# A change to a kernel

A Trainium2 kernel in Tile. Each change is traced through the code before it is run; then its result is given, and at the end why.

## The inputs

From the reference program:

~~~python
D_MODEL = 2048
BATCH = 1
SEQ = 256
DEPTH = 1
NSA_HEADS = 8
NSA_KV_HEADS = 2
NSA_GROUP = NSA_HEADS // NSA_KV_HEADS
HEAD_DIM = 128
NSA_DIM = NSA_HEADS * HEAD_DIM
NSA_KV_DIM = NSA_KV_HEADS * HEAD_DIM
CMP_BLOCK = 32
CMP_STRIDE = 16
SEL_BLOCK = 64
SEL_TOPK = 16
WINDOW = 512
WIN_Q_BLOCK = 128
SEL_Q_BLOCK = 64
ROPE_THETA = 10000.0
FORCE_SCORE = 1e9
DN_HEADS = 8
DN_HEAD_DIM = 128
DN_DIM = DN_HEADS * DN_HEAD_DIM
DN_CHUNK = 64
CONV_K = 4
D_FF = -(-(8 * D_MODEL) // (3 * 256)) * 256
NORM_EPS = 1e-6
NEG_INF = -1e30
IN_SPLITS = (NSA_DIM, 6 * NSA_KV_DIM, 3 * NSA_HEADS, 3 * DN_DIM, DN_DIM, DN_HEADS, DN_HEADS, 2 * D_MODEL)
N_IN = sum(IN_SPLITS)
kernel_name = 'hybrid_nsa_gdn_block'
_drawn_inputs = setup_inputs
def setup_inputs(seed: int = 0) -> dict:
    key = jax.random.key(seed)
    ks = jax.random.split(key, 24)
    def nrm(k, shape, fan_in):
        return jax.random.normal(k, shape, jnp.float32) * fan_in ** -0.5
    def gain(k, shape):
        return 1.0 + 0.02 * jax.random.normal(k, shape, jnp.float32)
    dt = jnp.exp(jax.random.uniform(ks[5], (DEPTH, DN_HEADS), jnp.float32, math.log(1e-3), math.log(1e-1)))
    return {
        'x': jax.random.normal(ks[0], (BATCH, SEQ, D_MODEL), jnp.float32),
        'norm1_w': gain(ks[1], (DEPTH, D_MODEL)),
        'w_in': nrm(ks[2], (DEPTH, D_MODEL, N_IN), D_MODEL),
        'conv_w': nrm(ks[3], (DEPTH, CONV_K, 1, 3 * DN_DIM), CONV_K),
        'a_log': jnp.log(jax.random.uniform(ks[4], (DEPTH, DN_HEADS), jnp.float32, 1.0, 16.0)),
        'dt_bias': dt + jnp.log(-jnp.expm1(-dt)),
        'dn_norm_w': gain(ks[6], (DEPTH, DN_HEAD_DIM)),
        'cmp_pe_k': 0.02 * jax.random.normal(ks[7], (DEPTH, CMP_BLOCK, HEAD_DIM), jnp.float32),
        'cmp_w1_k': nrm(ks[8], (DEPTH, CMP_BLOCK * HEAD_DIM, HEAD_DIM), CMP_BLOCK * HEAD_DIM),
        'cmp_w2_k': nrm(ks[9], (DEPTH, HEAD_DIM, HEAD_DIM), HEAD_DIM),
        'cmp_pe_v': 0.02 * jax.random.normal(ks[10], (DEPTH, CMP_BLOCK, HEAD_DIM), jnp.float32),
        'cmp_w1_v': nrm(ks[11], (DEPTH, CMP_BLOCK * HEAD_DIM, HEAD_DIM), CMP_BLOCK * HEAD_DIM),
        'cmp_w2_v': nrm(ks[12], (DEPTH, HEAD_DIM, HEAD_DIM), HEAD_DIM),
        'w_up_nsa': nrm(ks[13], (DEPTH, NSA_DIM, D_MODEL), NSA_DIM),
        'w_up_dn': nrm(ks[14], (DEPTH, DN_DIM, D_MODEL), DN_DIM),
        'w_o': nrm(ks[15], (DEPTH, D_MODEL, D_MODEL), D_MODEL),
        'norm2_w': gain(ks[16], (DEPTH, D_MODEL)),
        'w_ffn_gate': nrm(ks[17], (DEPTH, D_MODEL, D_FF), D_MODEL),
        'w_ffn_up': nrm(ks[18], (DEPTH, D_MODEL, D_FF), D_MODEL),
        'w_ffn_down': nrm(ks[19], (DEPTH, D_FF, D_MODEL), D_FF),
        'norm_f_w': gain(ks[20], (D_MODEL,)),
    }
def setup_inputs(seed=0):
    import zlib
    import numpy as np
    out = dict(_drawn_inputs(seed))
    spreads = {}
    factors = {'norm1_w': 4.38,
     'dn_norm_w': 8.0,
     'cmp_pe_k': 64.0,
     'cmp_pe_v': 64.0,
     'norm2_w': 13.811,
     'norm_f_w': 8.253}
    for name, (base, spread) in spreads.items():
        noise = np.random.default_rng([zlib.crc32(name.encode()), seed]).standard_normal(out[name].shape)
        drawn = base * np.exp(spread * noise) if base else spread * noise
        out[name] = __import__('jax').numpy.asarray(drawn.astype(out[name].dtype))
    for name, factor in factors.items():
        out[name] = (out[name] * factor).astype(out[name].dtype)
    return out
~~~

## The kernel

This version passes the check below. Parts that the changes do not touch are left out, as marked.

~~~python
import math
from contextlib import ExitStack
import concourse.bass as bass
import concourse.tile as tile
from concourse import mybir
F32 = mybir.dt.float32
F32R = mybir.dt.float32r
I32 = mybir.dt.int32
AF = mybir.ActivationFunctionType
OP = mybir.AluOpType
AX = mybir.AxisListType
P = 128
D = 2048
S = 256
# ... lines 15 to 20 stand in the diff
NEG = -1e30
SCALE = 128 ** -0.5
ZAB_W = [354, 354, 356]
CONSTS = [("ident", 128), ("utri", 128), ("offmask", 128), ("cm", 128), ("sel", 60), ("cmpm", 30),
          ("anyv", 2), ("rc", 256), ("rs", 256)]
SMALLS = [("cw", 96), ("n2", 16), ("pek", 32), ("pev", 32), ("w2k", 128), ("w2v", 128),
          ("dnw", 128), ("alog", 8), ("dtb", 8)]
def offsets(table):
    o, d = 0, {}
    for n, w in table:
        d[n] = (o, w)
        o += w
    return d, o
class Arena:
    def __init__(self):
        self.segs = {}
    def add(self, name, t, n):
        self.segs[name] = (t, [(0, n)])
    def idle(self, name, n):
        return self.segs[name][1] == [(0, n)]
    def drop(self, name, n):
        t, free = self.segs.pop(name)
        assert free == [(0, n)], (name, free)
    def alloc(self, shape, segs="m", p=P):
        n = math.prod(shape)
        n = (n + 7) // 8 * 8
        for s in segs:
            if s not in self.segs:
                continue
            t, free = self.segs[s]
            for i, (o, m) in enumerate(free):
                if m >= n:
                    free[i:i + 1] = [(o + n, m - n)] if m > n else []
                    return Buf(self, s, o, n, t[:p, o:o + math.prod(shape)], shape)
        raise MemoryError(f"arena: {shape} {n}: {[(k, v[1]) for k, v in self.segs.items()]}")
class Buf:
    def __init__(self, arena, seg, o, n, ap, shape):
        self.arena, self.seg, self.o, self.n = arena, seg, o, n
        if len(shape) == 2:
            ap = ap.rearrange("p (a b) -> p a b", b=shape[1])
        elif len(shape) == 3:
            ap = ap.rearrange("p (a b c) -> p a b c", b=shape[1], c=shape[2])
# ... lines 63 to 65 left out
    def free(self):
        f = self.arena.segs[self.seg][1]
        f.append((self.o, self.n))
# ... lines 69 to 75 left out
class Kern:
# ... lines 77 to 80 left out
    def nm(self, s):
        self.uid += 1
        return f"{s}{self.uid}"
    def add(self, gen, lane=0):
        self.lanes[lane].append(gen)
    def pump(self):
        for q in self.lanes:
            while q:
                try:
                    next(q[0])
                    break
                except StopIteration:
                    q.pop(0)
    def drain(self):
        while any(self.lanes):
            self.pump()
    def load(self, src, w, nk=4, parts=None):
        nc = self.nc
        raw = self.wp.tile([P, 2048], F32, tag="raw", bufs=3, name=self.nm("raw"))
        rv = raw[:, :nk * w].rearrange("p (k n) -> p k n", n=w)
        if parts:
            for i, (k0, k1) in enumerate(parts):
                self.on_load(k0, k1)
                (nc.scalar if i < 2 else nc.sync).dma_start(rv[:, k0:k1, :], src[:, k0:k1, :])
        else:
            nc.sync.dma_start(rv, src)
        return rv
    def split_one(self, rv, w, h, ahead):
        nc = self.nc
        hi = self.wp.tile([P, 1024], F32R, tag="hi", bufs=self.NH, name=self.nm("hi"))
        lo = self.wp.tile([P, 1088], F32R, tag="lo", bufs=self.NH, name=self.nm("lo"))
        hv = hi[:, :2 * w].rearrange("p (k n) -> p k n", n=w)
        lv = lo[:, :2 * w].rearrange("p (k n) -> p k n", n=w)
        with self.tc.high_priority(offset=self.HP):
            for k in range(2):
                self.pin(nc.scalar.activation(hv[:, k, :], rv[:, 2 * h + k, :], AF.Copy))
                ahead(2 * h + k)
                self.pin(nc.vector.tensor_tensor(lv[:, k, :], rv[:, 2 * h + k, :], hv[:, k, :].bitcast(F32), op=OP.subtract))
        return hv, lv
    def split(self, rv, w, h, o=0):
        nc = self.nc
        m = rv.shape[1] // 2
        hi = self.wp.tile([P, 1024], F32R, tag="hi", bufs=self.NH, name=self.nm("hi"))
        lo = self.wp.tile([P, 1088], F32R, tag="lo", bufs=self.NH, name=self.nm("lo"))
        hv = hi[:, :m * w].rearrange("p (k n) -> p k n", n=w)
        lv = lo[:, o:o + m * w].rearrange("p (k n) -> p k n", n=w)
        with self.tc.high_priority(offset=self.HP):
            nc.scalar.activation(hv, rv[:, m * h:m * h + m, :], AF.Copy)
            nc.vector.tensor_tensor(lv, rv[:, m * h:m * h + m, :], hv.bitcast(F32), op=OP.subtract)
        return hv, lv
    def group(self, srcs, acts, w=512, t_outer=False):
        if t_outer:
            ps = [self.aux("mm")[:], self.aux("mm")[:]]
        else:
            bank = self.pmain.tile([P, 2, 512], F32, tag="mm", name=self.nm("mm"))
            ps = [bank[:, t, :] for t in range(2)]
        n = len(srcs)
        tail = []
        for c, src in enumerate(srcs):
            rv = self.load(src, w)
            for h in range(2):
                hv, lv = self.split(rv, w, h)
                parts = []
                for k in range(2):
                    i = c * 4 + h * 2 + k
                    parts.append((w, acts(i), hv, lv, k, i == 0, i == 4 * n - 1))
                if t_outer and 2 * c + h >= 2 * n - 3:
                    tail += parts
                else:
                    for part in parts:
                        for t in range(2):
                            self.nat_mm(ps[t], t, *part)
                self.pump()
        for t in range(2):
            for part in tail:
                self.nat_mm(ps[t], t, *part)
        return ps
    def pair(self, srcs, acts, ws, first):
        bank = self.pmain.tile([P, 2, 512], F32, tag="mm", name=self.nm("mm"))
        ps = [[self.aux("mm")[:], self.aux("mm")[:]], [bank[:, t, :] for t in range(2)]]
        n = len(srcs[0])
        for c in range(n):
            for g in range(2):
                w, lead = ws[g], c == 0 and g == 0
                rv = self.load(srcs[g][c], w, parts=[(0, 1), (1, 2), (2, 4)] if lead else None)
                if g == (c == 0) and c + 1 < n:
                    first.load(c + 1)
                for h in range(2):
                    if lead:
                        hv, lv = self.split_one(rv, w, h, first.prep0)
                    else:
                        if g == 0:
                            first.prep(c, h)
                        hv, lv = self.split(rv, w, h)
                    for k in range(2):
                        i = c * 4 + h * 2 + k
                        for t in range(2):
                            self.nat_mm(ps[g][t], t, w, acts(i), hv, lv, k, i == 0, i == 4 * n - 1)
                    self.pump()
        return ps
    def group_t(self, srcs, acts, out=None):
        nc = self.nc
        ps = self.pmain.tile([P, 2, 512], F32, tag="mm", name=self.nm("mm"))[:, :, 0:256]
        n = len(srcs)
        for c, src in enumerate(srcs):
            rv = self.load(src, 256, nk=8)
            for h in range(2):
                hv, lv = self.split(rv, 256, h, 16 * self.nudge)
                self.nudge = False
                for p in range(3):
                    for k in range(4):
                        a = acts(c * 8 + h * 4 + k)
                        for f in range(2):
                            nc.tensor.matmul(ps[:, f], (hv, hv, lv)[p][:, k, f * P:f * P + P], a[:, p % 2, :],
                                             start=c + h + p + k == 0, stop=c == n - 1 and h + p + k == 6,
                                             skip_group_check=True)
                self.pump()
        if out is None:
            return ps
        nc.scalar.activation(out, ps, AF.Copy)
        return out
    def four(self, pool, tag, name, room, o):
        t = pool.tile([P, 4 * 2048 + room], F32R, tag=tag, name=name)
        return [t[:, o + 2048 * i:o + 2048 * (i + 1)].rearrange("p (l k n) -> p l k n", l=2, k=4) for i in range(4)]
    def hilo(self, out, v):
        self.hilo2(out[:, 0], out[:, 1], v)
    def hilo2(self, hi, lo, v):
        self.pin(self.nc.scalar.activation(hi, v, AF.Copy))
        self.nc.vector.tensor_tensor(lo, v, hi.bitcast(F32), op=OP.subtract)
    def nat_mm(self, ps, t, w, a, hv, lv, k, begin, last):
        nc = self.nc
        o = ps[:, :w]
        sl = slice(t * P, (t + 1) * P)
        nc.tensor.matmul(o, a[:, 0, sl], hv[:, k, :], start=begin, stop=False)
        nc.tensor.matmul(o, a[:, 0, sl], lv[:, k, :], start=False, stop=False)
        nc.tensor.matmul(o, a[:, 1, sl], hv[:, k, :], start=False, stop=last)
    def small(self, shape, name, dt=F32, bufs=None):
        kw = {} if bufs is None else dict(tag=name, bufs=bufs)
        tl = self.sp.tile([P] + list(shape), dt, name=self.nm(name), **kw)
        return tl
    def rsqrt(self, v, shape, tag):
        nc = self.nc
        y = self.small(shape, tag + "_y", bufs=2)
        u = self.small(shape, tag + "_u", bufs=2)
        nc.vector.tensor_scalar(y[:].bitcast(I32), v.bitcast(I32), -0.5, float(0x5F3759DF), op0=OP.mult, op1=OP.add)
        for _ in range(3):
# ... lines 227 to 230 left out
    def pin(self, ins):
        return self.tc.keep_in_program_order(ins)
    def aux(self, name="aux"):
        return self.paux.tile([P, 512], F32, tag="aux", bufs=3, name=self.nm(name))
    @staticmethod
    def v4(bank, b=128):
        return bank[:, :].rearrange("p (a b) -> p a b", b=b)
    def bc(self, col, n):
        a = col.shape[1]
        return col.unsqueeze(2).to_broadcast([P, a, n])
    def dn_small(self, ab):
        nc, V = self.nc, self.nc.vector
# ... lines 243 to 245 left out
        T = lambda n: self.small(sh, n)
        x, ax, e, den, s, z, q, r, g = [T("dn" + c) for c in "xaedszqrg"]
        eb = T("eb")
        nc.scalar.activation(eb[:], b, AF.Exp, scale=-1.0)
        V.tensor_scalar(eb[:], eb[:], 1.0, None, op0=OP.add)
        self.beta = T("beta")
        V.reciprocal(self.beta[:], eb[:])
        nega = self.small([8], "nega")
# ... lines 254 to 256 left out
        nc.scalar.activation(e[:], ax[:], AF.Exp, scale=-1.0)
        V.tensor_scalar(den[:], e[:], 2.0, None, op0=OP.add)
        V.reciprocal(den[:], den[:])
# ... lines 260 to 269 left out
        for _ in range(5):
            yield
        bank = self.aux("gcb")
        self.pin(nc.tensor.matmul(bank[:, :16], self.cs["utri"], g[:].rearrange("p a b -> p (a b)"), start=True, stop=True))
# ... lines 274 to 276 left out
        gbank = self.aux("gcT")
        nc.tensor.matmul(gbank[:16, :128], g[:].rearrange("p a b -> p (a b)"), self.cs["utri"], start=True, stop=True)
# ... lines 279 to 286 left out
        self.kd = self.small([8], "kd")
        self.brk = T("brk")
        yield
        for _ in range(3):
# ... lines 291 to 299 left out
        for _ in range(6):
            yield
        order = [(t, hg) for t in range(2) for hg in range(2)]
# ... lines 303 to 321 left out
        V = self.nc.vector
# ... lines 323 to 328 left out
        nc, V = self.nc, self.nc.vector
# ... lines 330 to 342 left out
        nc, V = self.nc, self.nc.vector
# ... lines 344 to 371 left out
        for _ in range(3):
# ... lines 373 to 385 left out
    def solve(self):
        nc, V = self.nc, self.nc.vector
# ... lines 388 to 391 left out
        bank = self.aux("bT")
# ... lines 393 to 396 left out
        for blk in range(4):
# ... lines 398 to 404 left out
        for b in range(4):
            sl = slice(32 * b, 32 * b + 32)
            nc.gpsimd.dma_start(scr[b].rearrange("h j i -> j h i"), self.MT[sl, :, sl])
        nc.gpsimd.dma_start(Lb[:64], scr[:].rearrange("b h j i -> (b h) j i"))
        self.D = ar.alloc([16, 128], "wm")
# ... lines 410 to 430 left out
        for b, sl in enumerate(diag):
            nc.gpsimd.dma_start(self.D[sl, :, sl], scrT[16 * b:16 * b + 16].rearrange("h i c -> i h c"))
        for _ in range(2):
# ... lines 434 to 436 left out
        for b, sl in enumerate(diag):
# ... lines 438 to 441 left out
        for _ in range(6):
            yield
    def prep_v(self, pre, cT, hg):
        nc, V = self.nc, self.nc.vector
        yield from self.conv_taps(pre, cT, 16 + hg * 4)
        for _ in range(2):
# ... lines 448 to 461 left out
        nc, V = self.nc, self.nc.vector
# ... lines 463 to 479 left out
        for _ in range(3):
# ... lines 481 to 490 left out
        for _ in range(2):
            yield
    def dn_main(self):
        nc, V = self.nc, self.nc.vector
# ... lines 495 to 537 left out
        def mm(lhs, rhs, name):
# ... lines 539 to 545 left out
        vn, St, o, tmp = {}, {}, {}, {}
# ... lines 547 to 610 left out
        nc, V = self.nc, self.nc.vector
# ... lines 612 to 626 left out
        nc, V = self.nc, self.nc.vector
        hs = slice(hg * 4, hg * 4 + 4)
        bank = self.aux("oT")
# ... lines 630 to 637 left out
        nc.scalar.activation(oh, bv, AF.Copy, scale=self.dnwc[:])
        V.scalar_tensor_tensor(ol, bv, self.dnwc[:], oh.bitcast(F32), op0=OP.mult, op1=OP.subtract)
        o.free()
    def rope(self, x):
        V = self.nc.vector
        t = self.ar.alloc([2, 256], "my")
        lo, hi = slice(0, 64), slice(64, 128)
        c, s = (self.cs[n].unsqueeze(1).to_broadcast([P, 2, 256]) for n in ("rc", "rs"))
        self.pin(V.tensor_tensor(t[lo], x[hi], s[hi], op=OP.mult))
        self.pin(V.tensor_tensor(t[hi], x[lo], s[lo], op=OP.mult))
        yield
        self.pin(V.tensor_tensor(x.ap, x.ap, c, op=OP.mult))
        self.pin(V.tensor_tensor(x.ap, x.ap, t.ap, op=OP.add))
        t.free()
        yield
    def nsa_kv(self):
        nc, V = self.nc, self.nc.vector
# ... lines 655 to 658 left out
        zt = self.xy.tile([P, ZW], F32R, tag="z", name="zkh")
# ... lines 660 to 685 left out
        for kind in range(2):
            bank = self.paux.tile([P, 512], F32, tag="acc", bufs=1, name=self.nm("hid"))
            for u in range(2):
                rv = self.load(self.t["w1"][kind * 2 + u], 512)
                for h in range(2):
                    hv, lv = self.split(rv, 512, h)
                    for k in range(2):
                        for q in range(2):
                            p = u * 8 + h * 4 + k * 2 + q
                            lhs = KH[:, kind, p:p + 67 * 16 + 1:16]
                            cs = slice(q * 256, q * 256 + 256)
# ... lines 697 to 719 left out
            if kind == 0:
                nc.tensor.matmul(bank[:, :30], self.sm["w2k"], y[:], start=True, stop=True)
                bv = bank[:, :30].rearrange("p (h c) -> p h c", h=2)
                hi, lo = zk[:, 0, :, 256:271], zk[:, 1, :, 256:271]
# ... lines 724 to 736 left out
    def nsa_q(self):
        nc, V = self.nc, self.nc.vector
# ... lines 739 to 792 left out
        def cmp_softmax(t, kvh):
            s = sc[t, kvh]
            sv = s[:, :, 0:15]
# ... lines 796 to 804 left out
            hi = pw[:, :, 0:64].rearrange("p j (a n) -> p j a n", a=2)[:, :, :, 0:15]
# ... lines 806 to 814 left out
        def transp(t, h, s):
            nb = t + 1
            bank = self.aux("pt")
            bv = self.v4(bank)
            for br in range(2):
                for kb in range(nb):
                    nc.tensor.transpose(bv[:, br * nb + kb, :], s[:, br, kb * P:(kb + 1) * P], self.cs["ident"])
            pt = ar.alloc([2 * nb, 128])
            nc.scalar.activation(pt.ap, bv[:, 0:2 * nb, :], AF.Copy)
            s.free()
            return pt
        def values(t, h, pt):
            kvh, nb, j = h // 4, t + 1, h % 4
            if j == 0:
                self.ob = self.paux.tile([P, 512], F32, tag="acc", bufs=1, name=self.nm("oacc"))
# ... lines 830 to 836 left out
        def cmp_values(t, kvh):
            ov = self.v4(self.ob)
            nc.tensor.matmul(self.ob[:], self.vcs[:96, kvh * 128:kvh * 128 + 128], self.pT[kvh][:96], start=False, stop=True, skip_group_check=True)
            if self.onsa is None:
                self.ar.drop("x", 4096)
                self.onsa = self.xy.tile([P, XW[0]], F32R, tag="x", name="onsa")[:, 48:].rearrange("p (l k n) -> p l k n", l=2, k=8)
            oh = self.onsa[:, 0, kvh * 4:kvh * 4 + 4, t * P:(t + 1) * P]
            ol = self.onsa[:, 1, kvh * 4:kvh * 4 + 4, t * P:(t + 1) * P]
            nc.scalar.activation(oh, ov, AF.Copy)
            V.tensor_tensor(ol, ov, oh.bitcast(F32), op=OP.subtract)
        heads = [(t, h) for t in range(2) for h in range(8)]
        ss, pts = {}, {}
        for i in range(len(heads) + 5):
# ... lines 850 to 868 left out
            for _ in range(2):
# ... lines 870 to 872 left out
    def build(self):
        ctx, tc, nc, t = self.ctx, self.tc, self.nc, self.t
        V = nc.vector
        self.NH = 3
        self.nudge = False
        self.HP = 600
        self.wp = ctx.enter_context(tc.tile_pool(name="wp", bufs=3))
        self.cp = ctx.enter_context(tc.tile_pool(name="cp", bufs=1))
        self.sp = ctx.enter_context(tc.tile_pool(name="sp", bufs=1))
        self.hp = ctx.enter_context(tc.tile_pool(name="hp", bufs=1))
        self.xy = ctx.enter_context(tc.tile_pool(name="xy", bufs=1))
        self.dram = ctx.enter_context(tc.tile_pool(name="dram", bufs=1, space=bass.MemoryType.DRAM))
        self.pmain = ctx.enter_context(tc.tile_pool(name="pmain", bufs=2, space=bass.MemoryType.PSUM))
        self.paux = ctx.enter_context(tc.tile_pool(name="paux", bufs=1, space=bass.MemoryType.PSUM))
# ... lines 887 to 890 left out
        self.cs = {n: ct[:, o:o + w] for n, (o, w) in co.items()}
# ... lines 892 to 895 left out
        nc.scalar.activation(warm[:], self.ones[:], AF.Copy)
        n1 = self.cp.tile([P, 16], F32, name="n1t")
        nc.sync.dma_start(n1[:], t["n1"])
        idle = self.aux("idle")
        for _ in range(9):
            self.pin(nc.tensor.matmul(idle[:, :128], self.ones[:, 0:1].to_broadcast([P, P]), self.ones[:, 1:2].to_broadcast([P, P]), start=True, stop=True))
        actx = ExitStack()
        MAIN = 12288
        ap_ = actx.enter_context(tc.tile_pool(name="arena", bufs=1))
        self.ar = Arena()
        main = ap_.tile([P, MAIN], F32, name="main")
        xs = self.xy.tile([P, XW[0]], F32, tag="x", name="xs")
        ys = self.xy.tile([P, XW[1]], F32, tag="y", name="ys")
        self.ar.add("m", main, MAIN)
        self.ar.add("x", xs, 4096)
        self.ar.add("y", ys, 4096)
        zs_ = self.xy.tile([P, ZW], F32, tag="z", name="zsg")
        ws_ = self.xy.tile([P, 4096], F32, tag="w", name="wsg")
        self.ar.add("z", zs_, ZW)
# ... lines 915 to 918 left out
        self.cq = self.small([2, 8], "cq")
# ... lines 920 to 922 left out
        hh = self.four(self.hp, "a", "hh", 16, 0)
        class First:
            def load(_, c):
                if c:
                    nc.sync.dma_start(xT[:, 4 * c:4 * c + 4, :], t["xT"][:, 4 * c:4 * c + 4, :])
            def part(_, k0, k1):
                nc.sync.dma_start(xT[:, k0:k1, :], t["xT"][:, k0:k1, :])
            def prep0(_, k):
                nw, hi, lo = n1[:, k:k + 1], hh[0][:, 0, k, :], hh[0][:, 1, k, :]
                self.pin(V.tensor_scalar(hi, xT[:, k, :], nw, None, op0=OP.mult))
                self.pin(V.scalar_tensor_tensor(lo, xT[:, k, :], nw, hi.bitcast(F32), op0=OP.mult, op1=OP.subtract))
            def prep(_, c, h):
                with tc.high_priority(offset=self.HP):
                    for k in (2 * h, 2 * h + 1):
                        kt = 4 * c + k
                        nw = n1[:, kt:kt + 1]
                        nc.scalar.activation(hh[c][:, 0, k, :], xT[:, kt, :], AF.Copy, scale=nw)
                        V.scalar_tensor_tensor(hh[c][:, 1, k, :], xT[:, kt, :], nw, hh[c][:, 0, k, :].bitcast(F32), op0=OP.mult, op1=OP.subtract)
        first = First()
        self.on_load = first.part
        hact = lambda k: hh[k // 4][:, :, k % 4, :]
        def norm_factor(ss, name):
            v = self.small([2], name + "v")
            V.tensor_scalar(v[:], ss, 1.0 / D, EPS, op0=OP.mult, op1=OP.add)
            r = self.rsqrt(v[:], [2], name)
            return r
        def row_bcast(r, name):
            bank = self.aux(name)
            for tt in range(2):
                self.pin(nc.tensor.matmul(bank[:, tt * P:(tt + 1) * P], r[:, tt:tt + 1].to_broadcast([P, P]), self.cs["ident"], start=True, stop=True))
# ... lines 953 to 956 left out
        ab = self.small([2, 16], "ab")
        self.gat = self.small([2, 24], "gat")
        rstd1 = self.small([2], "rstd1")
        def evac_zab(g, ps):
# ... lines 961 to 963 left out
            for tt in range(2):
                if g == 0:
                    V.tensor_scalar(ab[:, tt, :], ps[tt][:, 0:16], rstd1[:, tt:tt + 1], None, op0=OP.mult)
                    V.tensor_scalar(self.gat[:, tt, :], ps[tt][:, 16:40], rstd1[:, tt:tt + 1], None, op0=OP.mult)
                nc.scalar.activation(self.zs[:, tt, z0:z0 + w - o], ps[tt][:, o:w], AF.Silu, scale=rstd1[:, tt:tt + 1])
        def squares():
            for c in range(4):
                for _ in range(3):
                    yield
                if c == 2:
                    self.pin(nc.sync.dma_start(ct[:], t["consts"]))
                    self.pin(nc.sync.dma_start(st[:], t["smalls"]))
                self.pin(nc.scalar.activation(sq[:, c], xT[:, 4 * c:4 * c + 4, :], AF.Square))
                if c:
                    V.tensor_tensor(sq[:, 0], sq[:, 0], sq[:, c], op=OP.add)
        def rms1(ps):
            s1 = sq[:, 1, 0, :]
            V.tensor_reduce(s1, sq[:, 0].rearrange("p k n -> p n k"), axis=AX.X, op=OP.add)
            bank = self.aux("ssx")
            for tt in range(2):
                self.pin(nc.tensor.matmul(bank[:, tt:tt + 1], s1[:, tt * P:(tt + 1) * P], self.ones[:, 0:1], start=True, stop=True))
# ... lines 985 to 988 left out
            evac_zab(0, ps[0])
            yield
            evac_zab(1, ps[1])
# ... lines 992 to 996 left out
        ps = self.pair(zab[:2], hact, ZAB_W, first)
        self.add(rms1(ps))
        ps = self.group(zab[2], hact, ZAB_W[2])
        evac_zab(2, ps)
# ... lines 1001 to 1012 left out
        for n in ("rc", "rs"):
            V.tensor_tensor(self.cs[n], self.cs[n], self.R[:], op=OP.mult)
# ... lines 1015 to 1020 left out
        ps = self.group([t["nsav"][c] for c in range(4)], hact)
        self.vn = [self.ar.alloc([512]) for _ in range(2)]
        for tt in range(2):
            nc.scalar.activation(self.vn[tt].ap, ps[tt], AF.Copy, scale=rstd1[:, tt:tt + 1])
# ... lines 1025 to 1028 left out
        for g in range(16):
# ... lines 1030 to 1032 left out
            mg.append(m)
        self.drain()
        dact = lambda k: self.odn[:, :, k, :]
        nact = lambda k: self.onsa[:, :, k, :]
        for g in range(8):
            for m in (mg[g], mg[8 + g]):
                self.pin(nc.scalar.activation(m.ap, m.ap, AF.Sigmoid))
# ... lines 1040 to 1042 left out
        xa = self.four(self.hp, "a", "xa", 16, 16)
        xh = lambda g: xa[g // 2][:, :, g % 2 * 2:g % 2 * 2 + 2, :]
        for g in range(8):
# ... lines 1046 to 1049 left out
            if g:
                self.hilo(xh(g - 1), mg[7 + g].ap)
        self.hilo(xh(7), mg[15].ap)
        mact = lambda k: xa[k // 4][:, :, k % 4, :]
        actx.close()
        pb = ctx.enter_context(tc.tile_pool(name="pb", bufs=1, reuse_waits="tile"))
        x1 = []
        x1t = self.xy.tile([P, 2, D], F32, tag="w", name="x1t")
        for tt in range(2):
            xt = x1t[:, tt, :]
            nc.scalar.dma_start(xt, t["x"][:, tt, :])
            x1.append(xt)
        hh = self.four(pb, "h2", "h2", 48, 48)
        ss2 = self.small([2, 4], "ss2")
        for g in range(4):
            ps = self.group([t["wo"][g * 4 + c] for c in range(4)], mact)
            cs = slice(g * 512, g * 512 + 512)
            for tt in range(2):
                V.tensor_tensor(x1[tt][:, cs], ps[tt], x1[tt][:, cs], op=OP.add)
                junk = pb.tile([P, 512], F32, tag="tmp", bufs=4, name=self.nm("junk"))
                nc.scalar.activation(junk[:], x1[tt][:, cs], AF.Square, accum_out=ss2[:, tt, g:g + 1])
                bank = self.aux("x1T")
                bv = self.v4(bank)
                for j in range(4):
                    nc.tensor.transpose(bv[:, j, :], x1[tt][:, g * 512 + j * P:g * 512 + (j + 1) * P], self.cs["ident"])
                xw = pb.tile([P, 4, 128], F32, tag="tmp", bufs=4, name=self.nm("xw"))
                V.tensor_tensor(xw[:], bv, self.bc(self.sm["n2"][:, 4 * g:4 * g + 4], 128), op=OP.mult)
                self.hilo(hh[g][:, :, :, tt * P:(tt + 1) * P], xw[:])
        sst = self.small([2], "sst")
        V.tensor_reduce(sst[:], ss2[:], axis=AX.X, op=OP.add)
        r2 = norm_factor(sst[:], "r2")
        def bcast2():
            for _ in range(3):
                yield
            R2 = row_bcast(r2, "R2")
            self.nudge = True
# ... lines 1086 to 1164 stand in the diff
    ident = np.eye(P, dtype=f)
    utri = (i[:, None] <= i[None, :]).astype(f)
    offmask = (i[:, None] // 32 < i[None, :] // 32).astype(f)
    cm = np.where(i[None, :] <= i[:, None], 0.0, NEG).astype(f)
    sel = np.zeros((P, 2, 2, 15), f)
    for q in range(2):
        for h in range(2):
            for c in range(15):
                for l in range(2):
                    sel[l * 32 + h * 16 + c + q, q, h, c] = 1.0
                    sel[64 + l * 2 + q, q, h, c] = 1.0
    sel = sel.reshape(P, 60)
    tok = i[:, None, None] + P * np.arange(2)[None, :, None]
    end = np.arange(15)[None, None, :] * 16 + 31
    cmpm = np.where(end <= tok, 0.0, NEG).astype(f).reshape(P, 30)
    anyv = (tok[:, :, 0] >= 31).astype(f)
    inv = f(1.0) / (10000.0 ** (np.arange(0, P, 2) / P)).astype(f)
    ang = (np.arange(S, dtype=f)[:, None] * inv[None, :]).astype(f)
    cos, sin = np.cos(ang).astype(f), np.sin(ang).astype(f)
    rc = np.concatenate([cos, cos], axis=1).T
    rs = np.concatenate([sin, -sin], axis=1).T
    d = dict(ident=ident, utri=utri, offmask=offmask, cm=cm, sel=sel, cmpm=cmpm, anyv=anyv, rc=rc, rs=rs)
    return np.ascontiguousarray(np.concatenate([d[n] for n, _ in CONSTS], axis=1))
def pack(inp):
    import numpy as np
    C = np.ascontiguousarray
    def tiles(w, width):
        K, N = w.shape
# ... lines 1193 to 1200 left out
    out["x"] = C(x.reshape(2, P, D).transpose(1, 0, 2))
    zab = np.concatenate([w[:, 6680:6696], w[:, 2560:2584], w[:, 5656:6680]], axis=1)
    c0 = 0
    for i, n in enumerate(ZAB_W):
# ... lines 1205 to 1214 left out
    fg = tiles(g("w_ffn_gate"), 256).reshape(2 * NFG, 1, 2, P, 8, 256)
    fu = tiles(g("w_ffn_up"), 256).reshape(2 * NFG, 1, 2, P, 8, 256)
    out["wfg"] = np.concatenate([fg, fu], axis=1).reshape(NFG * 8, P, 8, 256)
    out["wd"] = tiles(g("w_ffn_down"), 512)
    w1 = [g("cmp_w1_k"), g("cmp_w1_v")]
    out["w1"] = C(np.stack([a.reshape(2, 2, 8, P, P).transpose(1, 3, 2, 0, 4) for a in w1]).reshape(4, P, 4, 512))
    rep = lambda v: np.broadcast_to(v[None, :], (P, v.shape[0]))
# ... lines 1222 to 1227 left out
    out["smalls"] = C(np.concatenate([d[n] for n, _ in SMALLS], axis=1))
    out["consts"] = host_consts(np)
    out["wf"] = C(rep(np.asarray(inp["norm_f_w"])))
    return out
def kernel(**inputs):
# ... lines 1233 to 1237 left out
    for name, a in pack(inputs).items():
        arrays[f"in_{name}"] = a
        aps[name] = nc.dram_tensor(f"in_{name}", a.shape, mybir.dt.from_np(a.dtype), kind="ExternalInput").ap()
    aps["out"] = nc.dram_tensor("out_y", (2, P, D), F32, kind="ExternalOutput").ap()
# ... lines 1242 to 1244 left out
    return r.results[0]["out_y"].reshape(1, S, D)
~~~

## The check

Each version is built for the chip and then run in the instruction-level simulator with its race detector on. The run must end, and the outputs must be finite and agree with the reference within bounds. A version can fail by a data race, a semaphore race, a deadlock, NaN or inf, wrong values, a read of memory that it has not written, or a refusal by the build. The simulator fills memory that was never written with NaN and refuses most reads of bytes that still belong to an earlier tile. Tile gives a tile its slot at its first write; tiles of one tag take their slots in the order in which the code first writes them, while other ready work may be reordered; a deadlock over slots is found when the kernel is built. The race detector takes semaphore waits and drains, with what follows from them, as order. Queue order serves between TensorE's matmuls and transposes, except in the row-tile case below; on another engine it does not order a compute instruction's write after an earlier compute instruction's read, whatever the distance. It also counts as data races, when nothing orders them, two engines on one PSUM bank and 32-partition quadrant, reads included; two matmuls from different row tiles of one tiling mode into one bank and quadrant; and two Pool instructions in which different Q7 cores both read or both write the same 16 partitions, the cores being counted from each operand's start partition. A wait on an engine's compute instruction covers its earlier compute instructions. Most reads of SBUF or PSUM bytes last written under another tensor's name are refused, padding included.

## Change 1, to the kernel above

~~~diff
--- before.py
+++ after.py
@@ -15,6 +15,7 @@
 NKT = D // P
 DFF = 5632
 NFG = DFF // 512
+SEVEN = (12, 13, 14, 15, 16, 17)
 EPS = 1e-6
 ZW = 4288
 XW = (4144, 4112, ZW)
@@ -1086,79 +1087,233 @@
             self.R2b = R2[:, None, :].to_broadcast([P, 2, 256])
         self.add(bcast2())
         h2 = lambda k: hh[k // 4][:, :, k % 4, :]
+        plain = [g for g in range(2 * NFG) if g not in SEVEN]
         fa = []
+        zt = None
         for g in range(2 * NFG):
-            i = g // 2
-            if g % 2 == 0:
-                if i < 4:
-                    if i == 0:
-                        fh = self.four(self.hp, "a", "fa", 16, 16)
-                    f = fh[i]
-                elif i < 10:
-                    if i % 2 == 0:
-                        j = i // 2 - 2
-                        xyt = self.xy.tile([P, XW[j]], F32R, tag="xyz"[j], name=f"fxy{i}")[:, 16 * (j == 1):][:, :4096].rearrange("p (a k n) -> p a k n", a=4, k=4)
-                    f = xyt[:, i % 2 * 2:i % 2 * 2 + 2]
-                else:
-                    f = pb.tile([P, 2064], F32R, name=f"fa{i}")[:, 16:].rearrange("p (l k n) -> p l k n", l=2, k=4)
-                fa.append(f)
             e = self.group_t([t["wfg"][g * 4 + c] for c in range(2)], h2)
             sgt = pb.tile([P, 2, 256], F32, tag="tmp", bufs=4, name=self.nm("sgt"))
             V.tensor_tensor(sgt[:], e, self.R2b, op=OP.mult)
             nc.scalar.activation(sgt[:], sgt[:], AF.Silu)
             nc.gpsimd.tensor_tensor(sgt[:], sgt[:], self.R2b, op=OP.mult)
             e = self.group_t([t["wfg"][g * 4 + 2 + c] for c in range(2)], h2)
+            if g in SEVEN:
+                if zt is None:
+                    zt = self.xy.tile([P, ZW], F32, tag="z", name="pairs")
+                    fp = [zt[:, 512 * o:512 * o + 512] for o in range(6)]
+                V.tensor_tensor(fp[SEVEN.index(g)].rearrange("p (k n) -> p k n", k=2), e, sgt[:], op=OP.mult)
+                continue
+            q = plain.index(g)
+            i = q // 2
+            if q % 2 == 0:
+                if i < 4:
+                    if i == 0:
+                        fh = self.four(self.hp, "a", "fa", 16, 16)
+                    f = fh[i]
+                else:
+                    j = i // 2 - 2
+                    if i % 2 == 0:
+                        xyt = self.xy.tile([P, XW[j]], F32R, tag="xyz"[j], name=f"fxy{i}")[:, 16 * (j == 1):][:, :4096].rearrange("p (a k n) -> p a k n", a=4, k=4)
+                    f = xyt[:, i % 2 * 2:i % 2 * 2 + 2]
+                fa.append(f)
             V.tensor_tensor(sgt[:], e, sgt[:], op=OP.mult)
-            self.hilo(fa[i][:, :, g % 2 * 2:g % 2 * 2 + 2, :], sgt[:])
-        fact = lambda k: fa[k // 4][:, :, k % 4, :]
-        w_ = pb.tile([P, 4 * 2048 + 48], F32, tag="h2", name="wf")[:, 0:D]
-        nc.scalar.dma_start(w_, t["wf"])
+            self.hilo(fa[i][:, :, q % 2 * 2:q % 2 * 2 + 2, :], sgt[:])
+        ct_ = pb.tile([P, 8240], F32R, tag="h2", name="comb")
+        v7 = lambda w: w.rearrange("p (m n) -> p m n", n=P)
+        left = [(v7(ct_[:, 1792 * q:1792 * q + 896]), v7(ct_[:, 1792 * q + 896:1792 * q + 1792])) for q in range(4)]
+        temp = lambda n: pb.tile([P, 512], F32, tag="tmp", bufs=4, name=self.nm(n))[:]
+        def sums(blk, s):
+            a11, a21, a12, a22 = blk
+            V.tensor_tensor(s[0], a21, a22, op=OP.add)
+            V.tensor_tensor(s[2], a11, a21, op=OP.subtract)
+            V.tensor_tensor(s[1], s[0], a11, op=OP.subtract)
+            V.tensor_tensor(s[3], a12, s[1], op=OP.subtract)
+        def parts(hi, lo, v):
+            nc.scalar.activation(hi, v, AF.Copy)
+            V.tensor_tensor(lo, v, hi.bitcast(F32), op=OP.subtract)
+        def lefts():
+            z4 = zt[:, 0:2048].rearrange("p (q k t n) -> p q k t n", q=4, k=2, t=2)
+            c4 = ct_[:, 0:7168].rearrange("p (q l m n) -> p q l m n", q=4, l=2, m=7)
+            s = [v7(temp("s")) for _ in range(4)]
+            sums((z4[:, :, 0, 0], z4[:, :, 0, 1], z4[:, :, 1, 0], z4[:, :, 1, 1]), s)
+            yield
+            parts(c4[:, :, 0, 0:2], c4[:, :, 1, 0:2], z4[:, :, :, 0])
+            parts(c4[:, :, 0, 2], c4[:, :, 1, 2], z4[:, :, 1, 1])
+            yield
+            for m in range(4):
+                parts(c4[:, :, 0, 3 + m], c4[:, :, 1, 3 + m], s[m])
+                if m % 2:
+                    yield
+            own = [temp("own") for _ in range(2)]
+            for q in range(2):
+                nc.scalar.activation(own[q], fp[4 + q], AF.Copy)
+            z2 = self.xy.tile([P, ZW], F32R, tag="z", name="comb2")
+            left.append((v7(z2[:, 0:896]), v7(z2[:, 896:1792])))
+            left.append((v7(ct_[:, 7168:8064]), v7(z2[:, 1792:2688])))
+            for q in range(2):
+                hi, lo = left[4 + q]
+                z1 = own[q].rearrange("p (k t n) -> p k t n", k=2, t=2)
+                s = v7(temp("s"))
+                sums((z1[:, 0, 0], z1[:, 0, 1], z1[:, 1, 0], z1[:, 1, 1]), [s[:, m] for m in range(4)])
+                yield
+                parts(hi[:, 0:2], lo[:, 0:2], z1[:, :, 0])
+                parts(hi[:, 2], lo[:, 2], z1[:, 1, 1])
+                parts(hi[:, 3:7], lo[:, 3:7], s)
+                yield
         ssf = self.small([2, 4], "ssf")
         sst = self.small([2], "sstf")
         rf = [None, None]
+        wf = [None] * 4
         def scaled(tt, q, eng):
             y = x1[tt][:, q * 512:q * 512 + 512]
             if q == 3:
-                self.pin(V.scalar_tensor_tensor(y, y, rf[tt][:], w_[:, 1536:2048], op0=OP.mult, op1=OP.mult))
+                self.pin(V.scalar_tensor_tensor(y, y, rf[tt][:], wf[3], op0=OP.mult, op1=OP.mult))
             elif eng is nc.scalar:
                 nc.scalar.activation(y, y, AF.Copy, scale=rf[tt][:])
             else:
                 eng.tensor_scalar(y, y, rf[tt][:], None, op0=OP.mult)
             (nc.scalar if eng is nc.scalar or q == 3 - tt else nc.sync).dma_start(t["out"][tt, :, q * 512:q * 512 + 512], y)
-        for g in range(4):
-            if g == 3:
+        b1 = self.pmain.tile([P, 2, 512], F32, tag="mm", name=self.nm("mm"))
+        one = [b1[:, 0, :], b1[:, 1, :], self.aux("mm")[:], self.aux("mm")[:]]
+        b2 = self.pmain.tile([P, 2, 512], F32, tag="mm", name=self.nm("mm"))
+        two = [b2[:, 0, :], b2[:, 1, :], self.aux("mm")[:], self.paux.tile([P, 512], F32, tag="acc", bufs=1, name="mmx")[:]]
+        self.add(lefts())
+        def halved(v):
+            m = v.shape[1]
+            hi = self.wp.tile([P, 1024], F32R, tag="hi", bufs=self.NH, name=self.nm("hi"))
+            lo = self.wp.tile([P, 1088], F32R, tag="lo", bufs=self.NH, name=self.nm("lo"))
+            hv = hi[:, :m * 512].rearrange("p (k n) -> p k n", n=512)
+            lv = lo[:, :m * 512].rearrange("p (k n) -> p k n", n=512)
+            with tc.high_priority(offset=self.HP):
+                nc.scalar.activation(hv, v, AF.Copy)
+                V.tensor_tensor(lv, v, hv.bitcast(F32), op=OP.subtract)
+            return hv, lv
+        for p in range(2):
+            acc, prod = (one, two) if p == 0 else (two, one)
+            begun = set()
+            def mm3(bank, ahi, alo, w, k, last=False):
+                begin = id(bank) not in begun
+                begun.add(id(bank))
+                hv, lv = w
+                nc.tensor.matmul(bank, ahi, hv[:, k, :], start=begin, stop=False)
+                nc.tensor.matmul(bank, ahi, lv[:, k, :], start=False, stop=False)
+                nc.tensor.matmul(bank, alo, hv[:, k, :], start=False, stop=last)
+            def weights(g):
+                raw = self.wp.tile([P, 2048], F32, tag="raw", name=self.nm("raw"))
+                rv = raw[:].rearrange("p (k n) -> p k n", n=512)
+                for c in range(2):
+                    nc.sync.dma_start(rv[:, 2 * c:2 * c + 2, :], t["wd"][(2 * p + c) * NFG + g // 2][:, g % 2 * 2:g % 2 * 2 + 2, :])
+                return rv
+            def four_of(q, c, w, ts=(0, 1), last=False):
+                a = fa[q // 2]
+                for k in range(2):
+                    for tt in ts:
+                        sl = slice(tt * P, tt * P + P)
+                        kk = q % 2 * 2 + k
+                        mm3(acc[2 * tt + c], a[:, 0, kk, sl], a[:, 1, kk, sl], w, k, last and k == 1)
+            def early():
+                p1, p5, p6, p7 = prod
+                ys = [x1[i // 2][:, 1024 * p + i % 2 * 512:][:, :512] for i in range(4)]
+                u, v, w = temp("u"), temp("v"), temp("w")
+                nc.scalar.activation(u, p1, AF.Copy)
+                V.tensor_tensor(ys[0], p1, ys[0], op=OP.add)
+                V.tensor_tensor(u, p6, u, op=OP.add)
+                yield
+                V.tensor_tensor(w, p5, u, op=OP.add)
+                V.tensor_tensor(v, p7, u, op=OP.add)
+                yield
+                V.tensor_tensor(ys[3], p5, ys[3], op=OP.add)
+                V.tensor_tensor(ys[1], w, ys[1], op=OP.add)
+                yield
+                V.tensor_tensor(ys[3], v, ys[3], op=OP.add)
+                V.tensor_tensor(ys[2], v, ys[2], op=OP.add)
+                yield
+            order = [(None, 0), (None, 1), (None, 2)]
+            for q in range(6):
+                order += [(q, 3 + 2 * q), (None, 4 + 2 * q)]
+            order += [(None, 15)]
+            tail = []
+            for n, (s7, q) in enumerate(order):
+                if s7 is not None:
+                    sv = weights(SEVEN[s7])
+                    hi, lo = left[s7]
+                    L = lambda bank, m, w, k, last=False: mm3(bank, hi[:, m, :], lo[:, m, :], w, k, last)
+                    end = s7 == 5
+                    p1, p5, p6, p7 = prod
+                rv = weights(plain[q])
+                if s7 is not None:
+                    w = halved(sv[:, 0:2, :])
+                    L(p1, 0, w, 0, end)
+                    L(acc[0], 1, w, 1)
+                    self.pump()
+                    w = halved(sv[:, 3:4, :])
+                    L(acc[1], 6, w, 0)
+                    d13 = pb.tile([P, 2, 512], F32, name="d13", tag="d13", bufs=1)
+                    d24 = pb.tile([P, 2, 512], F32, name="d24", tag="d24", bufs=1)
+                    with tc.high_priority(offset=self.HP):
+                        V.tensor_tensor(d13[:], sv[:, 2:4, :], sv[:, 0:4:2, :], op=OP.subtract)
+                    self.pin(nc.gpsimd.tensor_tensor(d24[:, 0, :], sv[:, 3, :], d13[:, 0, :], op=OP.subtract))
+                    self.pin(nc.gpsimd.tensor_tensor(d24[:, 1, :], sv[:, 1, :], d24[:, 0, :], op=OP.subtract))
+                for c in range(2):
+                    w = halved(rv[:, 2 * c:2 * c + 2, :])
+                    if p == 1 and 2 * n + c > 28:
+                        tail.append((q, c, w))
+                    else:
+                        four_of(q, c, w, last=n == len(order) - 1)
+                    if n or c:
+                        self.pump()
+                    if s7 is not None:
+                        w = halved((d13, d24)[c])
+                        if c == 0:
+                            L(p5, 3, w, 0, end)
+                            L(p7, 5, w, 1, end)
+                        else:
+                            L(p6, 4, w, 0, end)
+                            L(acc[2], 2, w, 1)
+                if s7 == 5:
+                    self.add(early())
+            for tt in range(2):
+                for q, c, w in tail:
+                    four_of(q, c, w, (tt,), q == 15)
+            self.drain()
+            for c in range(2):
+                wf[2 * p + c] = temp("wf")
+                cs = slice(1024 * p + 512 * c, 1024 * p + 512 * c + 512)
+                nc.scalar.dma_start(wf[2 * p + c], t["wf"][:, cs])
+            junk = temp("junk")
+            if p == 1:
                 self.pin(nc.scalar.activation(warm[:], self.ones[:], AF.Sqrt))
-            ps = self.group([t["wd"][g * NFG + c] for c in range(NFG)], fact, t_outer=g == 3)
-            cs = slice(g * 512, g * 512 + 512)
             for tt in range(2):
-                y = x1[tt][:, cs]
-                sv, part = sst[:, tt:tt + 1], ssf[:, tt, g:g + 1]
-                V.tensor_tensor(y, ps[tt], y, op=OP.add)
-                junk = pb.tile([P, 512], F32, tag="tmp", bufs=4, name=self.nm("junk"))
-                nc.scalar.activation(junk[:], y, AF.Square, scale=D ** -0.5, accum_out=part)
-                if g == 3 and tt == 1:
-                    scaled(0, 2, nc.scalar)
-                    scaled(0, 3, V)
-                if g == 3:
-                    root = self.small([1], f"root{tt}")
-                    nc.scalar.activation(root[:], part, AF.Sqrt, bias=sv)
-                V.tensor_scalar(sv, part, sv if g else EPS, None, op0=OP.add)
-                if g < 3:
-                    nc.gpsimd.tensor_tensor(y, y, w_[:, cs], op=OP.mult)
-                    continue
-                rf[tt] = r = self.small([1], f"rf{tt}")
-                V.reciprocal(r[:], root[:])
-                V.tensor_tensor(root[:], r[:], r[:], op=OP.mult)
-                V.scalar_tensor_tensor(root[:], root[:], -0.5, sv, op0=OP.mult, op1=OP.mult)
-                V.scalar_tensor_tensor(r[:], root[:], 1.5, r[:], op0=OP.add, op1=OP.mult)
-                if tt == 0:
-                    scaled(0, 0, nc.scalar)
-                    scaled(0, 1, nc.gpsimd)
-                else:
-                    scaled(1, 0, V)
-                    scaled(1, 1, nc.scalar)
-                    scaled(1, 2, V)
-                    scaled(1, 3, V)
+                for c in range(2):
+                    g = 2 * p + c
+                    cs = slice(g * 512, g * 512 + 512)
+                    y = x1[tt][:, cs]
+                    sv, part = sst[:, tt:tt + 1], ssf[:, tt, g:g + 1]
+                    V.tensor_tensor(y, acc[2 * tt + c], y, op=OP.add)
+                    nc.scalar.activation(junk, y, AF.Square, scale=D ** -0.5, accum_out=part)
+                    if g == 3 and tt == 1:
+                        scaled(0, 2, nc.scalar)
+                        scaled(0, 3, V)
+                    if g == 3:
+                        root = self.small([1], f"root{tt}")
+                        nc.scalar.activation(root[:], part, AF.Sqrt, bias=sv)
+                    V.tensor_scalar(sv, part, sv if g else EPS, None, op0=OP.add)
+                    if g < 3:
+                        nc.gpsimd.tensor_tensor(y, y, wf[g], op=OP.mult)
+                        continue
+                    rf[tt] = r = self.small([1], f"rf{tt}")
+                    V.reciprocal(r[:], root[:])
+                    V.tensor_tensor(root[:], r[:], r[:], op=OP.mult)
+                    V.scalar_tensor_tensor(root[:], root[:], -0.5, sv, op0=OP.mult, op1=OP.mult)
+                    V.scalar_tensor_tensor(r[:], root[:], 1.5, r[:], op0=OP.add, op1=OP.mult)
+                    if tt == 0:
+                        scaled(0, 0, nc.scalar)
+                        scaled(0, 1, nc.gpsimd)
+                    else:
+                        scaled(1, 0, V)
+                        scaled(1, 1, nc.scalar)
+                        scaled(1, 2, V)
+                        scaled(1, 3, V)
 def host_consts(np):
     f = np.float32
     i = np.arange(P)
~~~

### Trace

1. Hunks, in order.
 - `SEVEN` names six gate groups.
 - The FFN loop sends groups 12..17 to `zt` (tag z) and renumbers the rest through `plain` into `fa` (tags a, x, y). The old `fa10` tile in `pb` goes.
 - `ct_` takes tag h2. `lefts()` uses tmp temps and refills tag z as `comb2`.
 - `one`/`two` take all eight PSUM banks. `halved` and `weights` use tags hi, lo and raw. `d13`/`d24` are new in `pb`.
 - The down projection becomes two passes of two column tiles, with `early()`, `tail` and an epilogue that loads `wf` into tmp.

2. Is the numbering whole? `plain` is 0..11 and 18..21, 16 entries, so i runs 0..7. i = 0..3 takes `fh`, i = 4,5 takes x (j=0), and i = 6,7 takes y (j=1, offset 16, 16+4096 = 4112 = XW[1]). q=12 maps to g=18, and `weights(plain[q])` uses the same g, with `g // 2` and `g % 2 * 2` picking the k rows. `order` has 3+12+1 = 16 entries with q 0..15 once each. All 22 groups are covered.

3. Is the algebra right? `z4` is (q,k,t,n), so a11=(k0,t0), a21=(k0,t1), a12=(k1,t0), a22=(k1,t1). `sums` gives s0=a21+a22, s2=a11-a21, s1=s0-a11, s3=a12-s1. Slots are m0=a11, m1=a12, m2=a22, m3..6=s0..s3. In `sv`, 0=B11, 1=B21, 2=B12, 3=B22. `d13` = [B12-B11, B22-B12] = [T1,T3]. `d24[0]` = B22-T1 = T2 and `d24[1]` = B21-T2 = -T4.
 The products are p1=a11·B11, p5=s0·T1, p6=s1·T2, p7=s2·T3. Direct terms: acc[0]+=a12·B21, acc[1]+=s3·B22, acc[2]+=a22·(-T4).
 `early` adds p1 to ys[0], p1+p6+p5 to ys[1], p1+p6+p7 to ys[2], and p5+p1+p6+p7 to ys[3]. These are the four Winograd outputs, with the acc index 2*tt+c matching `ys`. The values agree.

4. Are start and stop flags right? `begun` is made anew per p and keyed by the ids of AP objects held in `one` and `two`, so ids stay distinct. Each accumulator is a whole bank, so one group's first_mm cannot clear another's bits. In p=1, `2 * n + c > 28` defers (14,1), (15,0), (15,1). The tail gives `last` only for q 15 and k 1, in both columns. The final flag lands on the last matmul of each bank.

5. PSUM space: `pmain` 2×2 banks, aux 3, acc 1, total 8. `one` takes b1 and two aux; `two` takes b2, the third aux and acc. No later `self.aux` call exists. Earlier x1T and R2 banks have been read out in program order before n=0.
 Does p=1 overwrite `two` before `early` reads it? `self.drain()` closes p=0 before p=1 is traced. `one` becomes `prod` at n=3 of p=1, after the p=0 epilogue's `V.tensor_tensor(y, acc[...], y)`, so the write-after-read is recorded on a live tile. ACT and VectorE both read p1 in `early`; Tile serialises same-bank pairs of engines.

6. Is `left` written before it is read? Pumps: n=0 gives one, n=1 two, n=2 two. Pump 1 ends after `sums`, pump 2 after m0..m2, pump 3 after m3 and m4, pump 4 after m5 and m6. Pump 5 writes `own`, appends left[4] and left[5], and does the q=4 sums. n=3 then reads left[0] complete. The remaining three resumptions all fall in n=3, while left[4] is read at n=11. `bcast2`, ahead in the lane, ended many pumps earlier.

7. Are the bytes named correctly? Left q<4 covers ct_[1792q, +1792), with hi at +0 and lo at +896, matching `c4`'s l stride of 7·128=896. left[4] is z2 0..1792. left[5] is ct_ 7168..8064 (within 8240) and z2 1792..2688. `z4` reads zt 0..2048, written by fp[0..3]; `own` reads 2048..3072, written by fp[4..5].
 Could comb2 land on a live zt? Its first write follows the two `own` copies, zt's last readers, and `z1` views `own`, so the slot release orders it.

8. The tmp slots, four. `s` uses four after the last sgt. Then own0, own1 and one s per q: four at most, with each s freed by its `parts`. Later come u, v, w; then wf, wf, junk. wf[0] and wf[1] are freed by the p=0 gpsimd multiplies before p=1's u, v, w must complete. At the end wf[2], wf[3] and junk need three. No cycle forms.

9. The hi/lo tags, NH=3. The tail holds three `w` with no further `halved` before its matmuls, so it just fits. Tag raw has three slots; an s7 trip holds sv and rv. sv is released by the second gpsimd subtract, which waits only on `d13`. `d13` with one buffer waits for the previous trip's `halved` and gpsimd reads. Those `halved` calls need hi slots freed by matmuls traced before them. Does any first write wait on a later one? None found.

10. Space in `pb`: `fa10` took 2064·4 = 8256 bytes; d13 and d24 take 2·4096 = 8192. h2 stays at 8240 words. SBUF use does not grow.

11. Operand rules. GpSimd touches only sv, d13, d24, y and wf, all SBUF. Every VectorE op has at most one PSUM tensor. Moving width is 512, one bank. ACT writes F32R copies as before. `d24[:, 1]` reads `d24[:, 0]` on the same engine; the Trainium skill warns that Pool order is no barrier between cores, but both operands start at partition 0, so each core reads its own 16 partitions, and Tile also tracks the dependency.
 One oddity: `halved((d13, d24)[c])` passes tiles rather than `[:]` views, and reads `v.shape[1]`. Other printed operands are views. Whether a bare tile is accepted is not shown by printed lines; it remains a build risk.

12. Epilogue order: g=0 seeds sv with EPS, and each tt sums g 0,1 then 2,3. `root` at g=3 uses bias sv holding parts 0..2, before sv is updated. scaled(0,2) follows the wf[2] multiply; scaled(·,3) uses wf[3], whose slot lives to the end. `early` is drained before y is squared. Winograd's extra rounding is small beside fp32 with hi/lo splits.

13. Weighing: no race, missing write or wrong term was found. The riskiest new access is comb2 taking the z slot under left[4]. It is closed by `nc.scalar.activation(own[q], fp[4 + q], AF.Copy)` standing before the first comb2 write. The residual doubt is the bare tile operand, a refusal by the build if it fails. The forecast is a pass.

Verdict before the run: it passes the check (chance of passing: 80 in 100).

### Result

The version passed the check. It also gave the right result on a Trainium2 chip.

## Why change 1 passed

A near version deadlocked:

~~~text
DeadlockException: Deadlock detected!
Tile hi1705_15155 (needed by I-15157, InstActivation from kernel.py::1189) is waiting for a slot of tag 'hi' of pool 'wp' (bufs=3); all of that tag's slots are held by hi1689_15114, hi1697_15136, hi1702_15146.
If the tiles on a line above must be live at the same time, raise bufs= for their tag or give some of them another tag.
  line 1400, in kernel: with tile.TileContext(nc) as tc, ExitStack() as ctx:
~~~

From that version to this one (the hunks that bear on the fault; 4 others are left out):

~~~diff
--- before.py
+++ after.py
@@ -1258,5 +1257,5 @@
                 for c in range(2):
                     w = halved(rv[:, 2 * c:2 * c + 2, :])
-                    if p == 1 and n > 12 and (n == 14 or c == 1):
+                    if p == 1 and 2 * n + c > 28:
                         tail.append((q, c, w))
                     else:
~~~

The place that breaks most easily is the `hi` tag: three slots, and every entry kept in `tail` holds one until the matmuls after the loop. `if p == 1 and 2 * n + c > 28:` defers (14,1), (15,0) and (15,1). That is exactly three, and no further `halved` call stands before the tail matmuls.

The near version's condition `n > 12 and (n == 14 or c == 1)` defers (13,1), (14,0), (14,1) and (15,1). The first three fill the tag. (15,0) is not deferred but still needs a slot, and the matmuls that would free one come later in code order.

The message fits by name count, back from the waiting tile. The oldest holder, hi1689, must be (13,1), although the printed lines account for only four of the seven names between it and hi1697. Of the rest, hi1697 is (14,0); `u`, `v`, `w` take 1699 to 1701; hi1702 is (14,1); a raw takes 1704; the waiting hi1705 is (15,0). The deciding rule comes from the message and from Tile's slot rule: tiles of one tag that are live together may not exceed `bufs`.

The near diff's other hunks are not printed and are not needed to explain this message; whether their old forms would run is not shown.

The trace in hindsight. Step 9 decided it: three held `w`, three slots. Two side claims are false. Step 9's second gpsimd subtract "waits only on `d13`": it reads `sv[:, 1, :]` and `d24[:, 0, :]`, the first subtract's output. Step 11's "GpSimd touches only sv, d13, d24, y and wf": it also multiplies `sgt` by `self.R2b`, and `scaled(0, 1, nc.gpsimd)` reads `rf[0]`. Step 5's R2 bank read-out rests on left-out lines. Step 13 ranked `comb2` riskiest; the near run puts the thin margin at the tail. The result settles the bare tile operand in `halved`: the build takes it, and the chip result was right.

To carry over, when a change defers matmuls past a loop, list the deferred trips by hand and, at each trip that allocates before the deferred work, count the tiles of each tag that the deferred trips before it hold, plus that trip's own; unless the deferred matmuls can be scheduled ahead of that trip's work, the count must at no trip exceed that tag's `bufs`.
